# A change to a kernel

A Trainium2 kernel in raw Bass for eight cores. Each change is traced through the code before it is run; then its result is given, and at the end why.

## The inputs

From the reference program:

~~~python
D_MODEL = 2048
BATCH = 8
SEQ = 2048
DEPTH = 1
HEAD_DIM = 64
MIX_WIDTH = D_MODEL
DIFF_WIDTH = MIX_WIDTH // 2
DIFF_HEADS = DIFF_WIDTH // (2 * HEAD_DIM)
SWA_WIDTH = MIX_WIDTH - DIFF_WIDTH
SWA_Q_HEADS = SWA_WIDTH // HEAD_DIM
SWA_KV_HEADS = SWA_Q_HEADS // 4
SWA_GROUP = SWA_Q_HEADS // SWA_KV_HEADS
WINDOW = 128
Q_BLOCK = 128
D_FF = -(-8 * D_MODEL // (3 * 256)) * 256
RMS_EPS = 1e-5
DIFF_Q_COLS = DIFF_HEADS * 2 * HEAD_DIM
DIFF_K_COLS = DIFF_HEADS * 2 * HEAD_DIM
DIFF_V_COLS = DIFF_HEADS * 2 * HEAD_DIM
SWA_Q_COLS = SWA_Q_HEADS * HEAD_DIM
SWA_K_COLS = SWA_KV_HEADS * HEAD_DIM
SWA_V_COLS = SWA_KV_HEADS * HEAD_DIM
IN_COLS = DIFF_Q_COLS + DIFF_K_COLS + DIFF_V_COLS + SWA_Q_COLS + SWA_K_COLS + SWA_V_COLS
def setup_inputs(seed: int = 0) -> dict:
    key = jax.random.key(seed)
    ks = jax.random.split(key, 16)
    f32 = jnp.float32
    nrm = lambda k, shape, s: jax.random.normal(k, shape, f32) * s
    return {
        "x": nrm(ks[0], (BATCH, SEQ, D_MODEL), 1.0),
        "attn_norm_w": 1.0 + nrm(ks[1], (DEPTH, D_MODEL), 0.02),
        "w_in": nrm(ks[2], (DEPTH, D_MODEL, IN_COLS), D_MODEL ** -0.5),
        "lambda_q1": nrm(ks[3], (DEPTH, HEAD_DIM), 0.1),
        "lambda_k1": nrm(ks[4], (DEPTH, HEAD_DIM), 0.1),
        "lambda_q2": nrm(ks[5], (DEPTH, HEAD_DIM), 0.1),
        "lambda_k2": nrm(ks[6], (DEPTH, HEAD_DIM), 0.1),
        "subln_w": 1.0 + nrm(ks[7], (DEPTH, 2 * HEAD_DIM), 0.02),
        "sinks": nrm(ks[8], (DEPTH, SWA_Q_HEADS), 0.5),
        "w_out": nrm(ks[9], (DEPTH, MIX_WIDTH, D_MODEL), MIX_WIDTH ** -0.5),
        "ffn_norm_w": 1.0 + nrm(ks[10], (DEPTH, D_MODEL), 0.02),
        "w_gate": nrm(ks[11], (DEPTH, D_MODEL, D_FF), D_MODEL ** -0.5),
        "w_up": nrm(ks[12], (DEPTH, D_MODEL, D_FF), D_MODEL ** -0.5),
        "w_down": nrm(ks[13], (DEPTH, D_FF, D_MODEL), D_FF ** -0.5),
        "final_norm_w": 1.0 + nrm(ks[14], (D_MODEL,), 0.02),
    }
~~~

## The kernel

This version passes the check below. Parts that the changes do not touch are left out, as marked.

~~~python
import math
from dataclasses import dataclass, field
import numpy as np
import concourse.bass as bass
import concourse.mybir as mybir
from concourse.bass_utils import run_bass_kernel_spmd
F32 = mybir.dt.float32
BF16 = mybir.dt.bfloat16
AF = mybir.ActivationFunctionType
ALU = mybir.AluOpType
AX = mybir.AxisListType
S = 2048
D = 2048
NK = 16
GT = 512
EPS = 1e-5
LAMBDA_INIT = 0.8 - 0.6 * math.exp(-0.3 * 0)
SLOPE_D = [2.0 ** (-8.0 * (h + 1) / 8) for h in range(8)]
SLOPE_S = [2.0 ** (-8.0 * (h + 1) / 16) for h in range(16)]
NSLOT = 5
NOBF = 3
XAHEAD = 4
LAG = 2
THIRDS = [(0, 15), (15, 30), (30, 44)]
SPANS = [(t, 0, GT) for _ in range(2) for t in range(4)] + [(0, 0, GT), (1, 0, GT), (2, 0, GT), (3, 0, 256), (3, 256, GT)]
NSPAN = len(SPANS)
UNITS = ([("d", h) for h in range(7, 1, -1)] + [("w", c, i) for c in range(2) for i in range(4)]
         + [("d", 1), ("d", 0)])
KBUF = [0, 1, 0, 1, 0, 1] + [0] * 4 + [1] * 4 + [0, 1]
VBUF = [0, 0, 1, 1, 0, 0] + [1] * 8 + [0, 0]
VSET = {4: 2, 6: 4, 14: 3}
def heads_of(u):
    return [u[1], u[1]] if u[0] == "d" else [8 * u[1] + u[2], 8 * u[1] + 4 + u[2]]
def chunk_of(u):
    return u[1] if u[0] == "d" else 8 + 4 * u[1] + u[2]
def qk_columns():
    cols = [np.arange(128) + h * 128 for h in range(8)]
    cols += [np.arange(128) + 1024 + h * 128 for h in range(8)]
    for c in range(2):
        for i in range(4):
            a, b = 8 * c + i, 8 * c + 4 + i
            cols.append(np.concatenate([np.arange(64) + 3072 + a * 64, np.arange(64) + 3072 + b * 64]))
    cols += [np.arange(128) + 4096 + c * 128 for c in range(2)]
    return cols
def v_columns():
    cols = [np.concatenate([np.arange(128) + 2048 + h * 128 for h in (a, a - 1)]) for a in (7, 5, 3, 1)]
    return cols + [np.arange(256) + 4352]
def out_rows():
    rows = [np.arange(1024)]
    for c in range(2):
        for i in range(4):
            for hd in (8 * c + i, 8 * c + 4 + i):
                rows.append(1024 + hd * 64 + np.arange(64))
    return np.concatenate(rows)
@dataclass
class Dense:
# ... lines 57 to 62 left out
    cost: float = 1.0
    first: bool = False
    k0: int = 0
    bank: int = 0
    cols: tuple = (0, GT)
    sid: int = -1
    seq: int = 0
@dataclass
class Item:
# ... lines 72 to 75 left out
    masks: list
    first: bool = False
    last: bool = False
BIAS_G = [(h, dd) for h in range(7, 1, -1) for dd in range(-3, 13)]
BIAS_D = [(0, h, d) for h in (1, 0) for d in range(5)] + [(1, h, d) for h in range(16) for d in range(2)]
BIAS_AT = {("g",) + b: n for n, b in enumerate(BIAS_G)}
BIAS_AT.update({b: len(BIAS_G) + n for n, b in enumerate(BIAS_D)})
NBIAS = len(BIAS_AT)
def far(h, d):
    return d > 0 and SLOPE_D[h] * (128 * (d - 1) + 1) > 124.0
def items_of(u, g, job):
    T0 = 4 * g
    out = []
    if u[0] == "d" and u[1] >= 2:
        h = u[1]
        for kt in range(T0):
            nq = sum(not far(h, T0 + j - kt) for j in range(4))
            if nq:
                b = BIAS_AT["g", h, T0 - kt]
                out.append(Item(job, [(kt, 0, nq, 0)], [(0, nq * 128, (b, b))],
                                [(kt, q, q * 128) for q in range(nq)], []))
        b = [BIAS_AT["g", h, -j] for j in range(4)]
        out.append(Item(job, [(T0, 0, 4, 0)], [(0, 512, (b[0], b[0]))],
                        [(T0, q, q * 128) for q in range(4)], [(0, 1, "C")]))
        out.append(Item(job, [(T0 + 1, 1, 3, 0), (T0 + 3, 3, 1, 384)],
                        [(0, 384, (b[1], b[1])), (384, 128, (b[3], b[3]))],
                        [(T0 + 1, q, (q - 1) * 128) for q in (1, 2, 3)] + [(T0 + 3, 3, 384)],
                        [(0, 1, "C"), (384, 1, "C")]))
        out.append(Item(job, [(T0 + 2, 2, 2, 0)], [(0, 256, (b[2], b[2]))],
                        [(T0 + 2, q, (q - 2) * 128) for q in (2, 3)], [(0, 1, "C")]))
    else:
# ... lines 107 to 119 left out
class Plan:
    def __init__(self):
        self.steps = []
        self.groups = []
# ... lines 124 to 135 left out
    def step(self, *s):
        self.steps.append(s)
    def bank(self):
        b = self.banks[self.turn % len(self.banks)]
        self.turn += 1
        return b
    def piece(self, *p):
        self.pieces.append(p)
        self.piece_last.append(-1)
        r = len(self.pieces) - 1
        slot = r if r <= NSLOT else (r - 1) % NSLOT
        self.slot.append(slot)
        self.slot_turn.append(self.slot[:r].count(slot) + 1)
        return r
    def follower(self, r):
        return None if r == NSLOT else r + NSLOT + (1 if r < NSLOT else 0)
    def begin(self, grp):
        n = len(self.groups)
        self.groups.append(grp)
        grp.bank = self.bank()
        grp.first = any(self.piece_last[r] < 0 for r in grp.pieces)
        kind = {"o": "x2", "d": "x2"}.get(grp.kind, grp.kind)
        self.empty[kind] += 1
        grp.seq = self.empty[kind]
        for r in grp.pieces:
            self.piece_last[r] = n
        return n
    def projections(self, units):
# ... lines 164 to 177 left out
        return out
    def whole(self, grp, empty=True):
        n = self.begin(grp)
        self.step("mm", n, 0, grp.count)
        if empty:
            self.step("ev", n)
        self.release(n)
        return n
    def release(self, n):
        for r in self.groups[n].pieces:
            if r in self.final and self.final[r] == id(self.groups[n]):
                if self.follower(r) is not None:
                    self.step("ld", self.follower(r))
    def stretch(self, groups):
        assert not self.rest
        self.rest = groups
        for grp in groups:
            for r in grp.pieces:
                self.final[r] = id(grp)
# ... lines 197 to 212 left out
    def after_group(self):
        for f in self.hooks:
            f()
    def flush(self):
        self.fill(1e6)
        self.owed = 0.0
    def run_jobs(self, jobs, reserve):
        lists = []
        for (n, g) in jobs:
            j = len(self.jobs)
            its = items_of(UNITS[n], g, j)
            first = len(self.items) + sum(len(x) for x in lists)
            lists.append(its)
            self.jobs.append((n, g, first, first + len(its) - 1))
        total = sum(len(x) for x in lists)
        work = sum((grp.count - (self.done if i == 0 else 0)) * grp.cost for i, grp in enumerate(self.rest))
        each = max(0.0, work - reserve * len(jobs)) / total
        boundary = min(reserve, work / len(jobs))
        for its in lists:
            for it in its:
                self.items.append(it)
                i = len(self.items) - 1
                self.step("qk", i)
                if i >= 1 and self.items[i - 1].masks:
                    self.step("mk", i - 1)
                self.fill(each / 2)
                self.later()
                if i >= LAG:
                    self.pv(i - LAG, boundary)
                self.fill(each / 2)
                self.rest_of_output()
    def pv(self, i, boundary):
        if self.items[i].first:
            self.fill(boundary)
        self.step("pv", i)
        if self.items[i].last:
            j = self.items[i].job
            self.step("f1", j)
            self.half_done.append(j)
            self.due.append([1, j])
    def rest_of_output(self):
        while self.half_done:
            self.step("f1b", self.half_done.pop(0))
    def later(self):
        for d in list(self.due):
            d[0] -= 1
            if d[0] < 0:
                self.due.remove(d)
                self.step("f2", d[1])
                self.step("tr", d[1])
# ... lines 263 to 272 left out
        for _ in range(3):
            self.fill(3)
            self.later()
    def build(self):
        self.final = {}
        self.owed = 0.0
        self.due = []
        self.hooks = []
        self.half_done = []
        self.opening()
        self.banks, self.turn = [0, 1], 0
        nu = len(UNITS)
        for s in range(nu - 2):
            self.stretch(self.projections([s + 1]))
            self.run_jobs([(s, g) for g in range(4)], 12 if UNITS[s][0] == "d" else 6)
            self.flush()
        p = self.projections([nu - 1])
        self.stretch([p[4 * (i % 2) + i // 2] for i in range(8)])
        kept = self.rest[-2:]
        self.rest = self.rest[:-2]
        self.run_jobs([(nu - 2, g) for g in range(4)] + [(nu - 1, 0), (nu - 1, 1)], 6)
        self.flush()
        self.rest = kept
        self.run_jobs([(nu - 1, 2)], 12)
        self.flush()
        for d in range(XAHEAD):
            self.step("xa", d)
        self.outproj_a(nu)
        self.outproj_b()
        self.ffn(0)
        self.ffn(1)
    def opening(self):
        q, k = self.piece("wi", UNITS[0][1]), self.piece("wi", 8 + UNITS[0][1])
        v = [[self.piece("wv", a, half) for half in range(2)] for a in range(2)]
        for r in range(NSLOT + 1):
            self.step("ld", r)
        waiting = []
        for tg in range(4):
            gq, gk = Dense("q", UNITS[0][1], tg, [q]), Dense("k", 8 + UNITS[0][1], tg, [k])
            gv = [Dense("v", a, 2 * tg + i, v[a], 2 * a, count=32, cost=0.5) for a in range(2) for i in range(2)]
            if tg == 3:
                for grp in (gq, gk, gv[1], gv[3]):
                    for r in grp.pieces:
                        self.final[r] = id(grp)
            self.step("x", tg, 0)
            for n in waiting[:2]:
                self.step("ev", n)
            self.step("x", tg, 1)
            for n in waiting[2:]:
                self.step("ev", n)
            if tg == 0:
                waiting = [self.begin(gq), self.begin(gk)]
                for i in range(NK):
                    for n in waiting:
                        self.step("mm", n, i, i + 1)
                waiting.append(self.whole(gv[0], False))
                self.step("S", tg, self.bank())
                waiting.append(self.whole(gv[1], False))
                self.step("B", tg, self.bank())
                waiting += [self.whole(x, False) for x in gv[2:]]
            elif tg == 1:
                waiting = [self.whole(gq, False)]
                self.step("S", tg, self.bank())
                waiting.append(self.whole(gk, False))
                self.step("B", tg, self.bank())
                waiting += [self.whole(x, False) for x in gv]
            else:
                self.step("S", tg, self.bank())
                waiting = [self.whole(gq, False)]
                self.step("B", tg, self.bank())
                waiting += [self.whole(x, False) for x in [gk] + gv]
        for n in waiting:
            self.step("ev", n)
    def outproj_a(self, nu):
        while self.due:
            self.later()
        groups = []
        for d in range(NK):
            r = self.piece("wo", d)
            groups += [Dense("o", d, tg, [r], sid=4 + tg) for tg in range(2)]
        for grp in groups:
            for r in grp.pieces:
                self.final[r] = id(grp)
        self.hooks = [self.square_last, self.next_x]
        self.sums = []
        self.rest = groups[:12]
        self.run_jobs([(nu - 1, 3)], 12)
        self.drain()
        self.flush()
        self.banks = list(range(8))
        self.step("wide")
        self.rest = groups[12:]
        for _ in range(3):
            self.fill(8)
            self.later()
        self.flush()
        self.step("xb")
        self.sums_out()
        self.hooks = []
        assert not self.due
    def next_x(self):
        grp = self.groups[-1]
        if grp.tg == 1 and grp.a + XAHEAD < NK:
            self.step("xa", grp.a + XAHEAD)
    def square_last(self):
        grp = self.groups[-1]
        self.step("sq", grp.sid, grp.a)
        self.sums_out()
        if grp.a:
            self.sums.append((grp.sid, grp.a))
    def sums_out(self):
        while self.sums:
            self.step("ac", *self.sums.pop(0))
    def outproj_b(self):
        groups = []
        for d in range(NK):
            r = self.piece("wo", d)
            groups += [Dense("o", d, tg, [r], sid=4 + tg) for tg in (2, 3)]
        self.stretch(groups)
        h2 = [(tg, k) for tg in (0, 1) for k in range(NK)]
        for n in range(32):
            self.fill(16)
            self.square_last()
            if n in (1, 2):
                self.step("S", 4 + n - 1, self.bank())
            if n in (3, 4):
                self.step("B", 4 + n - 3, self.bank())
            for _ in range(2):
                if n >= 4 and h2 and (h2[0][0] == 0 or n >= 5):
                    self.step("h2", *h2.pop(0))
            if n >= 3:
                self.step("xl", n + 5)
        self.sums_out()
        assert not h2
    def ffn(self, half):
        tgs = (2 * half, 2 * half + 1)
        n = 0
        h2 = [(tg, k) for k in range(NK) for tg in (2, 3)] if half == 0 else []
        fo = [(8 + tg, d) for d in range(NK) for tg in (0, 1)] if half == 1 else []
        sid = 6 if half == 0 else 8
        for j in range(3):
            if half == 0:
                self.step("rl", j)
        count = 0
        for t, (f0, f1) in enumerate(THIRDS):
            for f in range(f0, f1):
                for kind in ("g", "u"):
                    r = self.piece("w" + kind, f)
                    self.final[r] = 0
                    pair = [Dense(kind, f, tg, [r]) for tg in tgs]
                    self.final[r] = id(pair[1])
                    for grp in pair:
                        self.whole(grp)
                        count += 1
                        if count in (2, 3):
                            self.step("S", sid + count - 2, self.bank())
                        if count in (5, 6):
                            self.step("B", sid + count - 5, self.bank())
                        if count > 6 and h2:
                            self.step("h2", *h2.pop(0))
                            if len(h2) >= 3:
                                self.step("rl", 32 - len(h2) + 2)
                        if count > 6 and fo:
                            self.step("fo", *fo.pop(0))
                            if len(fo) % 2 == 0:
                                self.step("xr", 15 - len(fo) // 2)
                if half == 1 and t == 2 and f % 2:
                    self.step("lw", (f - f0) // 2)
            self.sums = []
            if half == 1 and t == 2:
                self.last_third()
                break
            for d in range(NK):
                r = self.piece("wd", d, t)
                pair = [Dense("d", d, tg, [r], count=f1 - f0, k0=t, sid=8 + tg) for tg in tgs]
                self.final[r] = id(pair[1])
                for grp in pair:
                    self.whole(grp)
                    if t == 2:
                        self.square_last()
            self.sums_out()
    def last_third(self):
        for d in range(7, NK):
            self.step("lw", d)
        fo = []
        for sid in range(10, NSPAN):
            tg, c0, c1 = SPANS[sid]
            for d in range(NK):
                self.whole(Dense("d", d, tg, [], count=14, k0=2, cols=(c0, c1), sid=sid))
                self.square_last()
                if sid > 10 and d == 1:
                    self.step("S", sid - 1, self.bank())
                if sid > 10 and d == 3:
                    self.step("B", sid - 1, self.bank())
                    fo += [(sid - 1, x) for x in range(NK)]
                if fo:
                    self.step("fo", *fo.pop(0))
                if fo and sid == 12:
                    self.step("fo", *fo.pop(0))
            self.sums_out()
        for f in fo:
            self.step("fo", *f)
        self.step("S", NSPAN - 1, self.bank())
        self.step("B", NSPAN - 1, self.bank())
        for d in range(NK):
            self.step("fo", NSPAN - 1, d)
def build_nc():
    nc = bass.Bass("TRN2", target_bir_lowering=False)
    PE, ACT, DVE, POOL, SP = nc.tensor, nc.scalar, nc.vector, nc.gpsimd, nc.sync
    plan = Plan()
    steps, groups, items, jobs, pieces = plan.steps, plan.groups, plan.items, plan.jobs, plan.pieces
    def din(name, shape):
        return nc.dram_tensor(name, shape, F32, kind="ExternalInput").ap()
    xT = din("xT", [D, S])
    wi = din("wi", [26, 128, 2048])
    wv = din("wv", [5, 2, 128, 2048])
    wo = din("wo", [16, 128, 2048])
    wg = din("wg", [44, 128, 2048])
    wu = din("wu", [44, 128, 2048])
    wd = din("wd", [16, 128, 44 * 128])
    params = din("params", [128, 448])
    out = nc.dram_tensor("out", [D, S], F32, kind="ExternalOutput").ap()
    x2s = nc.dram_tensor("x2s", [32, 128, GT], F32, kind="Internal").ap()
# ... lines 496 to 502 left out
    def at(name, shape, dt, offset):
        return nc.alloc_sbuf_tensor_at(name, shape, dt, offset=offset)
    hT = at("hT", [128, NK, S], BF16, at_a)
    X2 = at("X2", [128, NK, 1024], F32, at_a)
    stage = [at(f"stage{i}", [128, NK, GT], F32, at_b + i * 32768) for i in range(2)]
    OB = at("OB", [128, NK, S], BF16, at_b)
    Qb = [at(f"Q{i}", [128, S], BF16, at_c + i * 4096) for i in range(2)]
    Kb = [at(f"K{i}", [128, S], BF16, at_c + 8192 + i * 4096) for i in range(2)]
    Vd = [at(f"Vd{i}", [128, 16, 2, 130], BF16, at_c + 16384 + i * 8448) for i in range(2)]
    Vs = at("Vs", [128, 16, 4, 66], BF16, at_c + 16384 + 8448)
    pT = at("pT", [128, 3, 2, GT], BF16, at_c + 33280)
    ost = at("ost", [128, 4, 128], F32, at_c + 39424)
    sqo = at("sqo", [128, 4, 128], F32, at_c + 41472)
    obf = at("obf", [128, NOBF, 4, 128], BF16, at_c + 43520)
    sq_in = at("sq_in", [128, 3, GT], F32, at_c + 33280)
    acc_in = [at(f"acc_in{i}", [128, GT], F32, at_c + 39424 + i * 2048) for i in range(2)]
    sqr = at("sqr", [128, 2, GT], F32, at_c)
    sg = at("sg", [128, 2, GT], F32, at_c + 4096)
    act = at("act", [128, 15, 1024], BF16, at_c + 8192)
    XS = at("XS", [128, 8, GT], F32, at_c + 16384)
    RS = at("RS", [128, 3, GT], F32, at_c + 39424)
    rbc = at("rbc", [128, 4, GT], F32, at_e)
    wr = at("wr", [128, NSLOT, 2048], BF16, at_d)
    wx = at("wx", [128, 2048], BF16, at_c + 4096)
    place = {"at": at_f}
    def const(name, shape, dt):
        n = 2 if dt == BF16 else 4
        for q in shape[1:]:
            n *= q
        t = at(name, shape, dt, place["at"])
        place["at"] += (n + 31) // 32 * 32
        return t
# ... lines 535 to 561 left out
    ps = nc.alloc_psum_tensor("ps", [128, 8, GT], F32)
    def sem(name):
        return nc.alloc_semaphore(name)
# ... lines 565 to 567 left out
    s_w = [sem(f"s_w{i}") for i in range(NSLOT + 1)]
    s_wl = [sem(f"s_wl{d}") for d in range(NK)]
    s_xa = [sem(f"s_xa{d}") for d in range(NK)]
    s_xl = [sem(f"s_xl{i}") for i in range(8)]
    s_xt = [sem(f"s_xt{i}") for i in range(8)]
    s_rl = [sem(f"s_rl{i}") for i in range(3)]
    s_st = [sem(f"s_st{d}") for d in range(NK)]
    s_sl = sem("s_sl")
    s_dg = sem("s_dg")
    s_qk = sem("s_qk")
    s_pv = sem("s_pv")
    s_tr = [sem(f"s_tr{i}") for i in range(NOBF)]
    s_S, s_B = sem("s_S"), sem("s_B")
    s_sq = sem("s_sq")
    s_rb = sem("s_rb")
    s_vev = sem("s_vev")
    s_exp = sem("s_exp")
# ... lines 585 to 587 left out
    s_v = sem("s_v")
    s_qke = sem("s_qke")
    s_msk = sem("s_msk")
    s_dch = sem("s_dch")
    s_fr = sem("s_fr")
    s_vq = sem("s_vq")
    s_obf = sem("s_obf")
    s_x2 = sem("s_x2")
    s_h2 = sem("s_h2")
    s_glu = sem("s_glu")
    s_fo = sem("s_fo")
    s_rs = sem("s_rs")
    s_rq = sem("s_rq")
    s_von = sem("s_von")
    exp_end, mk_end, diff_seq = [], [], {}
    ne = nm = 0
    for it in items:
        e = []
        for m in range(2):
            ne += len(it.exps)
            e.append(ne)
        exp_end.append(e)
        nm += 1 if it.masks else 0
        mk_end.append(nm)
    for j, (n, g, a, b) in enumerate(jobs):
        if UNITS[n][0] == "d":
            diff_seq[j] = len(diff_seq) + 1
    ac_done = [15, 30, 45, 60, 90, 90, 120, 120, 150, 150, 165, 180, 195]
    n_sum = {"q": s_qke, "k": s_qke, "v": s_vev, "o": s_x2, "d": s_x2, "g": s_sil, "u": s_glu}
    seq = {"q": 0, "v": 0, "o": 0, "g": 0, "u": 0}
    qk_ready, v_ready, x2_at = {}, {}, {}
    for s in steps:
        if s[0] == "ev":
            grp = groups[s[1]]
            kind = {"k": "q", "d": "o"}.get(grp.kind, grp.kind)
            seq[kind] += 1
            grp.seq = seq[kind]
            if kind == "q":
                qk_ready[grp.kind, grp.a, grp.tg] = grp.seq
            if grp.kind == "o" or grp.kind == "d" and grp.k0 == 2:
                x2_at[grp.sid, grp.a] = grp.seq
            if kind == "v":
                v_ready[grp.a, grp.tg] = grp.seq
    last_of = {}
    for i, it in enumerate(items):
        for (kt, q, col) in it.blocks:
            last_of[it.job, q] = i
    def q_row(u):
        return u[1] if u[0] == "d" else 16 + 4 * u[1] + u[2]
    def k_row(u):
        return 8 + u[1] if u[0] == "d" else 24 + u[1]
    def v_set(u):
        return (7 - u[1]) // 2 if u[0] == "d" else 4
    def v_block(n, kt, m):
        u = UNITS[n]
        if u[0] == "d":
            return Vd[VBUF[n]][:, kt, 1 - u[1] % 2, :]
        return Vs[:, kt, 2 * u[1] + m, :]
    def pv_place(n, m, q):
        if UNITS[n][0] == "w":
            return 5 + m, q * 66
        return (5 + m, q * 130) if q < 3 else (7, m * 130)
    def tile_of(tg, d, c0=0, c1=GT):
        return X2[:, d, tg % 2 * GT + c0:tg % 2 * GT + c1]
    def acc_of(sid):
        tg, c0, c1 = SPANS[sid]
        return acc_in[tg % 2][:] if sid < 4 else rbc[:, 2 + tg % 2, c0:c1]
    def rbc_of(sid):
        tg, c0, c1 = SPANS[sid]
        return rbc[:, tg if sid < 4 else tg % 2, c0:c1]
    def kept(d, f):
        return OB[:, d % 8 * 2 + f // 7, d // 8 * 1024 + f % 7 * 128:d // 8 * 1024 + (f % 7 + 1) * 128]
    def score_bank(i, m):
        return 2 + (2 * i + m) % 3
    def slot(r):
        s = plan.slot[r]
        return wr[:, s, :] if s < NSLOT else wx[:]
    def turned(j):
        return s_tr[j % NOBF], 64 * (j // NOBF + 1)
    def pe_program():
        freed = [None] * 8
        st = {"x2": 0, "glu": 0, "third": -1}
        def take(b, sem_, value):
            if freed[b] is not None:
                PE.wait_ge(*freed[b])
            freed[b] = (sem_, value)
        def inputs(n, grp, i):
            if grp.kind == "q" and grp.unit == 0:
                PE.wait_ge(s_hT, grp.tg * 16 + i + 1)
            if grp.kind == "o" and i == 0 and grp.a == 0:
                last_j = len(jobs) - 4 + grp.tg
                for j in range(last_j - NOBF + 1, last_j + 1):
                    PE.wait_ge(*turned(j))
            if grp.kind == "g" and i == 0 and grp.a == 0:
                PE.wait_ge(s_h2, 16 * (grp.tg + 1) if grp.tg < 2 else 64)
            if grp.kind == "d" and i == 0 and st["third"] != (grp.tg // 2, grp.k0):
                PE.wait_ge(s_glu, st["glu"] - 2)
            if grp.kind == "d" and i == grp.count - 1 and st["third"] != (grp.tg // 2, grp.k0):
                PE.wait_ge(s_glu, st["glu"])
                st["third"] = (grp.tg // 2, grp.k0)
        def dense(n, a, b):
            grp = groups[n]
            if a == 0:
                take(grp.bank, n_sum[grp.kind], grp.seq)
                if not grp.pieces and grp.sid == 10:
                    PE.wait_ge(s_wl[grp.a], 32)
                if grp.first:
# ... lines 695 to 716 left out
        def scores(i):
# ... lines 718 to 720 left out
            if it.first:
                PE.wait_ge(s_qke, max(qk_ready["q", q_row(u), g], qk_ready["k", k_row(u), g]))
            if i >= 1:
                PE.wait_ge(s_exp, exp_end[i - 1][0])
# ... lines 725 to 727 left out
            for x, (kt, q0, nq, col) in enumerate(it.mms):
                for m in range(2):
                    r = slice(m * 64, (m + 1) * 64)
                    c = (4 * g + q0) * 128
                    ins = PE.matmul(out=ps[:, score_bank(i, m), col:col + nq * 128],
                                    lhsT=Kb[KBUF[n]][r, kt * 128:(kt + 1) * 128],
                                    rhs=Qb[n % 2][r, c:c + nq * 128], start=True, stop=True)
                    if x == len(it.mms) - 1:
                        ins.then_inc(s_qk, 1)
        def values(i):
# ... lines 738 to 740 left out
            if it.first:
# ... lines 742 to 747 left out
                st["opened"] = set()
                if u[0] == "w" and jobs[it.job - 1][0] != n and UNITS[n - 1][0] == "d":
                    PE.wait_ge(s_von, 3)
            if it.masks:
# ... lines 752 to 754 left out
            for x, (kt, q, col) in enumerate(it.blocks):
                for m in range(2):
                    b, c = pv_place(n, m, q)
                    v = v_block(n, kt, m)
                    w = 130 if u[0] == "d" else 66
                    ins = PE.matmul(out=ps[:, b, c:c + w], lhsT=pT[:, i % 3, m, col:col + 128], rhs=v,
                                    start=b not in st["opened"], stop=last_of[it.job, q] == i, skip_group_check=True)
                    st["opened"].add(b)
            ins.then_inc(s_pv, 1)
        def sums(sid, b):
            acc = acc_of(sid)
            n = (SPANS[sid][2] - SPANS[sid][1]) // 128
            take(b, s_v, sid + 1)
            PE.wait_ge(s_ac, ac_done[sid])
            for j in range(n):
                ins = PE.matmul(out=ps[:, b, j:j + 1], lhsT=acc[:, j * 128:(j + 1) * 128], rhs=ones[:, 0:1],
                                start=(j == 0), stop=True, skip_group_check=True)
            ins.then_inc(s_S, 1)
        def spread(sid, b):
            take(b, s_rb, sid + 1)
            PE.wait_ge(s_rs, sid + 1)
            for j in range((SPANS[sid][2] - SPANS[sid][1]) // 128):
                ins = PE.matmul(out=ps[:, b, j * 128:(j + 1) * 128],
                                lhsT=rst[:, sid, j:j + 1].broadcast_to([128, 128]), rhs=identf[:],
                                start=(j == 0), stop=True, skip_group_check=True)
            ins.then_inc(s_B, 1)
        PE.wait_ge(s_set_pool, 12)
        PE.wait_ge(s_von, 2)
        for s in steps:
            if s[0] == "wide":
                for b in (2, 3, 4):
                    freed[b] = (s_exp, exp_end[-1][1])
                for b in (5, 6, 7):
                    freed[b] = (s_fr, len(jobs))
            if s[0] == "mm":
                dense(*s[1:])
            elif s[0] == "qk":
                scores(s[1])
            elif s[0] == "pv":
                values(s[1])
            elif s[0] == "S":
                sums(*s[1:])
            elif s[0] == "B":
                spread(*s[1:])
    def act_program():
        st = {"ring": 0}
        def exps(i):
            it = items[i]
            if i == 0:
                ACT.wait_ge(s_ac, 60)
            if i >= 3:
                ACT.wait_ge(s_pv, i - 2)
            for m in range(2):
                ACT.wait_ge(s_qk, 2 * i + m + 1)
                for (col, nc_, b) in it.exps:
                    ACT.activation(out=pT[:, i % 3, m, col:col + nc_], in_=ps[:, score_bank(i, m), col:col + nc_],
                                   func=AF.Exp, scale=0.125, bias=bias[:, b[m]:b[m] + 1]).then_inc(s_exp, 1)
        def square(sid, k, src):
            if k == 0:
                if sid >= 2:
                    ACT.wait_ge(s_S, min(sid - 1, 10))
                dst = acc_of(sid)
            else:
                r = st["ring"]
                st["ring"] += 1
                n = 3 if sid < 4 else 2
                if r >= n:
                    ACT.wait_ge(s_ac, r - n + 1)
                dst = sq_in[:, r % 3, :] if sid < 4 else sqr[:, r % 2, SPANS[sid][1]:SPANS[sid][2]]
            ACT.activation(out=dst, in_=src, func=AF.Square).then_inc(s_sq, 1)
        def empty(n):
            grp = groups[n]
            if grp.kind == "v":
                ACT.wait_ge(s_dg, n + 1)
                if grp.a < 2:
                    ACT.wait_ge(s_rs, grp.tg // 2 + 1)
                for j in range(2):
                    t = 2 * grp.tg + j
                    src = ps[:, grp.bank, j * 256:(j + 1) * 256]
                    if grp.a < 4:
                        dst, src = Vd[VBUF[grp.unit]][:, t, :, 0:128], src.rearrange("p (h e) -> p h e", h=2)
                    else:
                        dst, src = Vs[:, t, :, 0:64], src.rearrange("p (h e) -> p h e", h=4)
                    ins = ACT.activation(out=dst, in_=src, func=AF.Copy, scale=rst[:, t // 4, t % 4:t % 4 + 1])
                ins.then_inc(s_vev, 1)
            elif grp.kind == "g":
                ACT.wait_ge(s_dg, n + 1)
                if grp.seq > 2:
                    ACT.wait_ge(s_glu, grp.seq - 2)
                ACT.activation(out=sg[:, (grp.seq - 1) % 2, :], in_=ps[:, grp.bank, :],
                               func=AF.Silu).then_inc(s_sil, 1)
        def constants():
            ACT.wait_ge(s_set_dve, 4)
            ACT.activation(out=lsm[:, 2:4], in_=lsm[:, 0:2], func=AF.Exp).then_inc(s_set_act, 1)
            ACT.wait_ge(s_set_pool, 12)
            for h in range(16):
                ACT.activation(out=sinkp[:, h:h + 1], in_=Td[:, 0:1], func=AF.Exp, scale=SLOPE_S[h],
                               bias=sinkbc[:, h:h + 1]).then_inc(s_set_act, 1)
        for s in steps:
            if s[0] == "x":
                for k in range(8 * s[2], 8 * s[2] + 8):
                    if k % 4 == 0:
                        ACT.wait_ge(s_x[s[1] % 2][k // 4], 16 * (s[1] // 2 + 1))
                    square(s[1], k, stage[s[1] % 2][:, k, :])
                if s[1:] == (0, 1):
                    constants()
            elif s[0] == "qk":
                exps(s[1])
            elif s[0] == "ev":
                empty(s[1])
            elif s[0] == "sq":
                sid, d = s[1:]
                tg, c0, c1 = SPANS[sid]
                ACT.wait_ge(s_x2, x2_at[sid, d])
                square(sid, d, XS[:, (2 * d + tg - 2) % 8, :] if sid in (6, 7) else tile_of(tg, d, c0, c1))
            elif s[0] == "B":
                sid, b = s[1:]
                ACT.wait_ge(s_B, sid + 1)
                if sid in (4, 5):
                    ACT.wait_ge(s_qke, 104)
                elif sid in (6, 7):
                    ACT.wait_ge(s_h2, 32)
                elif sid in (8, 9):
                    ACT.wait_ge(s_h2, 64)
                elif sid >= 10:
                    ACT.wait_ge(s_fo, 32)
                ACT.activation(out=rbc_of(sid), in_=ps[:, b, 0:SPANS[sid][2] - SPANS[sid][1]],
                               func=AF.Copy).then_inc(s_rb, 1)
    def dve_program():
        st = {"sq": 0, "ac": 0, "dch": 0, "h2": 0, "x2": {}}
        sq_at = {}
        def chained(ins):
            ins.then_inc(s_dch, 1)
            st["dch"] += 1
        def add_square(sid, k):
            DVE.wait_ge(s_sq, sq_at[sid, k])
            if st["ac"]:
                DVE.wait_ge(s_ac, st["ac"])
            r = st["ac"]
            acc = acc_of(sid)
            src = sq_in[:, r % 3, :] if sid < 4 else sqr[:, r % 2, SPANS[sid][1]:SPANS[sid][2]]
            st["ac"] += 1
            DVE.tensor_tensor(out=acc, in0=acc, in1=src, op=ALU.add).then_inc(s_ac, 1)
        def prepare(tg, half):
            for k in range(8 * half, 8 * half + 8):
                if k % 4 == 0:
                    DVE.wait_ge(s_x[tg % 2][k // 4], 16 * (tg // 2 + 1))
                DVE.tensor_scalar(out=hT[:, k, tg * GT:(tg + 1) * GT], in0=stage[tg % 2][:, k, :],
                                  scalar1=nw[:, 0, k:k + 1], scalar2=None, op0=ALU.mult).then_inc(s_hT, 1)
                st["sq"] += 1
                sq_at[tg, k] = st["sq"]
                if k >= 2 and (tg or k < 8):
                    add_square(tg, k - 1)
            if half:
                for k in range(NK - 1 if tg else 7, NK):
                    add_square(tg, k)
        def empty(n):
            grp = groups[n]
            if grp.kind in ("v", "g"):
                return
            src = ps[:, grp.bank, grp.cols[0]:grp.cols[1]]
            if grp.kind in ("q", "k"):
                if grp.unit == 0:
                    DVE.wait_ge(s_rb, grp.tg + 1)
                DVE.wait_ge(s_dg, n + 1)
                dst = Qb[grp.unit % 2] if grp.kind == "q" else Kb[KBUF[grp.unit]]
                DVE.tensor_tensor(out=dst[:, grp.tg * GT:(grp.tg + 1) * GT], in0=src, in1=rbc[:, grp.tg, :],
                                  op=ALU.mult).then_inc(s_qke, 1)
            elif grp.kind == "u":
                if grp.seq == 1:
                    for i in range(8):
                        DVE.wait_ge(s_xt[i], 64)
                DVE.wait_ge(s_sil, grp.seq)
                DVE.wait_ge(s_dg, n + 1)
                f = grp.a - THIRDS[grp.a // 15][0]
                DVE.tensor_tensor(out=act[:, f, grp.tg % 2 * GT:(grp.tg % 2 + 1) * GT],
                                  in0=sg[:, (grp.seq - 1) % 2, :], in1=src, op=ALU.mult).then_inc(s_glu, 1)
            else:
                if grp.kind == "o" and grp.tg >= 2:
                    j = 2 * grp.a + grp.tg - 2
                    DVE.wait_ge(s_xl[j % 8], 16 * (j // 8 + 1))
                    dst = XS[:, j % 8, :]
                else:
                    dst = tile_of(grp.tg, grp.a, *grp.cols)
                    before = st["x2"].get((grp.tg, grp.a))
                    if before:
                        DVE.wait_ge(s_x2, before)
                    else:
                        DVE.wait_ge(s_xa[grp.a], 16 if grp.tg < 2 else 32)
                    st["x2"][grp.tg, grp.a] = grp.seq
                DVE.wait_ge(s_dg, n + 1)
                DVE.tensor_tensor(out=dst, in0=src, in1=dst, op=ALU.add).then_inc(s_x2, 1)
# ... lines 947 to 961 left out
        def diff_output(j, last):
            DVE.wait_ge(s_pv, last + 1)
            o5 = ps[:, 5, 0:390].rearrange("p (q e) -> p q e", e=130)
            o6 = ps[:, 6, 0:390].rearrange("p (q e) -> p q e", e=130)
            o7 = ps[:, 7, 0:260].rearrange("p (m e) -> p m e", e=130)
            chained(DVE.reciprocal(out=rr[:, 1, 0:3], in_=o6[:, :, 128]))
            chained(DVE.reciprocal(out=rr[:, :, 3], in_=o7[:, :, 128]))
# ... lines 969 to 981 left out
        def head_squares(j):
            DVE.wait_ge(s_fr, j + 1)
            chained(DVE.tensor_tensor(out=sqo[:], in0=ost[:], in1=ost[:], op=ALU.mult))
            DVE.wait_ge(s_dch, st["dch"])
            chained(DVE.tensor_reduce(out=ssq[:], in_=sqo[:], axis=AX.X, op=ALU.add))
            DVE.wait_ge(s_dch, st["dch"])
            DVE.tensor_scalar(out=vq[:], in0=ssq[:], scalar1=1.0 / 128, scalar2=EPS, op0=ALU.mult,
                              op1=ALU.add).then_inc(s_vq, 1)
# ... lines 990 to 1004 left out
        def normalised(j):
            DVE.wait_ge(s_rq, diff_seq[j])
            if j >= NOBF:
                DVE.wait_ge(*turned(j - NOBF))
            for q in range(4):
                ins = DVE.scalar_tensor_tensor(out=obf[:, j % NOBF, q, :], in0=ost[:, q, :], scalar=rq[:, q:q + 1],
                                               in1=sublnbc, op0=ALU.mult, op1=ALU.mult)
            ins.then_inc(s_obf, 1)
        def ffn_input(tg, k):
            if tg < 2:
                if k == 0:
                    DVE.wait_ge(s_rb, 4 + tg + 1)
                    DVE.wait_ge(s_x2, 32)
                src = tile_of(tg, k)
            else:
                j = 2 * k + tg - 2
                if j == 0:
                    DVE.wait_ge(s_rb, 8)
                DVE.wait_ge(s_rl[j % 3], 16 * (j // 3 + 1))
                src = RS[:, j % 3, :]
            DVE.scalar_tensor_tensor(out=OB[:, k, tg * GT:(tg + 1) * GT], in0=src, scalar=nw[:, 1, k:k + 1],
                                     in1=rbc[:, tg % 2, :], op0=ALU.mult, op1=ALU.mult).then_inc(s_h2, 1)
        def final(sid, d):
            tg, c0, c1 = SPANS[sid]
            if d == 0:
                DVE.wait_ge(s_rb, sid + 1)
            DVE.wait_ge(s_x2, x2_at[sid, d])
            dst = tile_of(tg, d, c0, c1)
            DVE.scalar_tensor_tensor(out=dst, in0=dst, scalar=nw[:, 2, d:d + 1], in1=rbc_of(sid),
                                     op0=ALU.mult, op1=ALU.mult).then_inc(s_fo, 1)
        def constants():
            DVE.wait_ge(s_par, 16)
            DVE.tensor_tensor(out=lam4[:, 0, :], in0=lam4[:, 0, :], in1=lam4[:, 1, :], op=ALU.mult).then_inc(s_set_dve, 1)
            DVE.tensor_tensor(out=lam4[:, 2, :], in0=lam4[:, 2, :], in1=lam4[:, 3, :], op=ALU.mult).then_inc(s_set_dve, 1)
            DVE.wait_ge(s_set_dve, 2)
            DVE.tensor_reduce(out=lsm[:, 0:1], in_=lam4[:, 0, :], axis=AX.X, op=ALU.add).then_inc(s_set_dve, 1)
            DVE.tensor_reduce(out=lsm[:, 1:2], in_=lam4[:, 2, :], axis=AX.X, op=ALU.add).then_inc(s_set_dve, 1)
            DVE.wait_ge(s_set_pool, 12)
            for h in range(7, 1, -1):
                b = BIAS_AT["g", h, -3]
                DVE.tensor_scalar(out=bias[:, b:b + 16], in0=Tg[:], scalar1=SLOPE_D[h], scalar2=None,
                                  op0=ALU.mult).then_inc(s_set_dve, 1)
            for h in (1, 0):
                b = BIAS_AT[0, h, 0]
                DVE.tensor_scalar(out=bias[:, b:b + 5], in0=Td[:], scalar1=SLOPE_D[h], scalar2=None,
                                  op0=ALU.mult).then_inc(s_set_dve, 1)
            for h in range(16):
                b = BIAS_AT[1, h, 0]
                DVE.tensor_scalar(out=bias[:, b:b + 2], in0=Td[:, 0:2], scalar1=SLOPE_S[h], scalar2=None,
                                  op0=ALU.mult).then_inc(s_set_dve, 1)
            DVE.wait_ge(s_set_act, 1)
            DVE.tensor_tensor(out=lsm[:, 4:5], in0=lsm[:, 3:4], in1=lsm[:, 2:3], op=ALU.subtract).then_inc(s_set_dve, 1)
            DVE.tensor_scalar(out=sublnbc, in0=sublnbc, scalar1=1.0 - LAMBDA_INIT, scalar2=None,
                              op0=ALU.mult).then_inc(s_set_dve, 1)
            DVE.wait_ge(s_set_dve, 30)
            DVE.tensor_scalar(out=nlam[:], in0=lsm[:, 4:5], scalar1=-LAMBDA_INIT, scalar2=None,
                              op0=ALU.add).then_inc(s_set_dve, 1)
            DVE.wait_ge(s_set_dve, 31)
            DVE.wait_ge(s_set_act, 17)
# ... lines 1064 to 1102 left out
        def made(ins):
            ins.then_inc(s_set_pool, 1)
            st["set"] += 1
        def selected(tile, op, fill, base_, pattern, cm):
            POOL.wait_ge(s_set_pool, st["set"])
            made(POOL.affine_select(out=tile[:], in_=tile[:], compare_op=op, fill=fill, base=base_, pattern=pattern,
                                    channel_multiplier=cm))
        def source(name, a, *more):
            if name == "wi":
                return wi[a], 2048
            if name == "wv":
                return wv[a, more[0]], 2048
            if name == "wd":
                f0, f1 = THIRDS[more[0]]
                return wd[a][:, f0 * 128:f1 * 128], (f1 - f0) * 128
            return {"wo": wo, "wg": wg, "wu": wu}[name][a], 2048
        def load(r):
            if r >= len(pieces):
                return
            if r > NSLOT:
                POOL.wait_ge(s_dg, plan.piece_last[before[r]] + 1)
            src, n = source(*pieces[r])
            POOL.dma_start(out=slot(r)[:, 0:n], in_=src).then_inc(s_w[plan.slot[r]], 16)
        def load_kept(d):
            if d == 0:
                POOL.wait_ge(s_dg, last_in[0] + 1)
            if d == 8:
                POOL.wait_ge(s_dg, last_in[1] + 1)
            for h in range(2):
                f0 = (THIRDS[2][0] + 7 * h) * 128
                c = d // 8 * 1024
                POOL.dma_start(out=OB[:, d % 8 * 2 + h, c:c + 896], in_=wd[d][:, f0:f0 + 896]).then_inc(s_wl[d], 16)
        before = {plan.follower(r): r for r in range(len(pieces))}
# ... lines 1136 to 1178 left out
    def sp_program():
        st = {"fo": 0, "sq": 64}
        sq_at = {}
        def x_load(tg):
            if tg == 1:
                SP.wait_ge(s_w[3], 16)
            if tg >= 2:
                SP.wait_ge(s_hT, 16 * (tg - 1))
                SP.wait_ge(s_sq, 16 * (tg - 1))
            for q in range(4):
                SP.dma_start(out=stage[tg % 2][:, 4 * q:4 * q + 4, :],
                             in_=xT_k[:, 4 * q:4 * q + 4, tg * GT:(tg + 1) * GT]).then_inc(s_x[tg % 2][q], 16)
        def second_half_x(j):
            d, tg = j // 2, 2 + j % 2
            if j >= 8:
                SP.wait_ge(s_xt[j % 8], 16 * (j // 8))
                SP.wait_ge(s_sq, sq_at[(j - 8) // 2, 2 + j % 2])
            SP.dma_start(out=XS[:, j % 8, :],
                         in_=xT[d * 128:(d + 1) * 128, tg * GT:(tg + 1) * GT]).then_inc(s_xl[j % 8], 16)
        SP.dma_start(out=par[:], in_=params).then_inc(s_par, 16)
        x_load(0)
        for tg in range(1, 4):
            x_load(tg)
        for s in steps:
# ... lines 1203 to 1233 left out
            elif s[0] == "rl":
# ... lines 1235 to 1238 left out
                else:
                    SP.wait_ge(s_h2, 32 + j - 2)
                SP.dma_start(out=RS[:, j % 3, :], in_=x2s[j]).then_inc(s_rl[j % 3], 16)
            elif s[0] == "fo":
                sid, d = s[1:]
                tg, c0, c1 = SPANS[sid]
                st["fo"] += 1
                SP.wait_ge(s_fo, st["fo"])
                SP.dma_start(out=out[d * 128:(d + 1) * 128, tg * GT + c0:tg * GT + c1],
                             in_=tile_of(tg, d, c0, c1)).then_inc(s_st[d] if sid < 10 else s_sl, 16)
# ... lines 1249 to 1262 left out
_NC_CACHE = {}
def kernel(x, attn_norm_w, w_in, lambda_q1, lambda_k1, lambda_q2, lambda_k2, subln_w, sinks, w_out,
# ... lines 1265 to 1268 left out
    def by_column(w, cols):
        return w[:, cols].reshape(-1, 128, len(cols)).transpose(1, 0, 2).reshape(128, -1)
# ... lines 1271 to 1273 left out
    shared = {
# ... lines 1275 to 1280 left out
        "params": f(np.concatenate([w.reshape(16, 128).T for w in norms] + [np.tile(v, (128, 1)) for v in small], axis=1)),
# ... lines 1282 to 1289 left out
~~~

## The check

Each version is built for the chip and then run in the instruction-level simulator with its race detector on. The run must end, and the outputs must be finite and agree with the reference within bounds. A version can fail by a data race, a semaphore race, a deadlock, NaN or inf, wrong values, a read of memory that it has not written, or a refusal by the build. The simulator fills memory that was never written with NaN and refuses most reads of bytes that still belong to an earlier tile.

## Change 1, to the kernel above

~~~diff
--- before.py
+++ after.py
@@ -22,7 +22,8 @@
 XAHEAD = 4
 LAG = 2
 THIRDS = [(0, 15), (15, 30), (30, 44)]
-SPANS = [(t, 0, GT) for _ in range(2) for t in range(4)] + [(0, 0, GT), (1, 0, GT), (2, 0, GT), (3, 0, 256), (3, 256, GT)]
+SPANS = [(t, 0, GT) for _ in range(2) for t in range(4)] + [(0, 0, GT), (1, 0, GT), (2, 0, GT),
+                                                           (3, 0, 256), (3, 256, 384), (3, 384, GT)]
 NSPAN = len(SPANS)
 UNITS = ([("d", h) for h in range(7, 1, -1)] + [("w", c, i) for c in range(2) for i in range(4)]
          + [("d", 1), ("d", 0)])
@@ -295,8 +296,6 @@
         self.rest = kept
         self.run_jobs([(nu - 1, 2)], 12)
         self.flush()
-        for d in range(XAHEAD):
-            self.step("xa", d)
         self.outproj_a(nu)
         self.outproj_b()
         self.ffn(0)
@@ -315,41 +314,36 @@
                     for r in grp.pieces:
                         self.final[r] = id(grp)
             self.step("x", tg, 0)
+            if tg:
+                self.step("rb", tg - 1)
             for n in waiting[:2]:
                 self.step("ev", n)
             self.step("x", tg, 1)
             for n in waiting[2:]:
                 self.step("ev", n)
-            if tg == 0:
-                waiting = [self.begin(gq), self.begin(gk)]
-                for i in range(NK):
-                    for n in waiting:
-                        self.step("mm", n, i, i + 1)
-                waiting.append(self.whole(gv[0], False))
-                self.step("S", tg, self.bank())
-                waiting.append(self.whole(gv[1], False))
-                self.step("B", tg, self.bank())
-                waiting += [self.whole(x, False) for x in gv[2:]]
-            elif tg == 1:
-                waiting = [self.whole(gq, False)]
-                self.step("S", tg, self.bank())
-                waiting.append(self.whole(gk, False))
-                self.step("B", tg, self.bank())
-                waiting += [self.whole(x, False) for x in gv]
-            else:
-                self.step("S", tg, self.bank())
-                waiting = [self.whole(gq, False)]
-                self.step("B", tg, self.bank())
-                waiting += [self.whole(x, False) for x in [gk] + gv]
+            waiting = [self.begin(gq), self.begin(gk)]
+            for i in range(NK):
+                for n in waiting:
+                    self.step("mm", n, i, i + 1)
+            waiting.append(self.whole(gv[0], False))
+            self.step("S", tg, self.bank())
+            waiting.append(self.whole(gv[1], False))
+            self.step("B", tg, self.bank())
+            waiting += [self.whole(x, False) for x in gv[2:]]
+        self.step("rb", 3)
         for n in waiting:
             self.step("ev", n)
     def outproj_a(self, nu):
+        self.step("xa", 0)
         while self.due:
             self.later()
+        for d in range(1, XAHEAD):
+            self.step("xa", d)
         groups = []
         for d in range(NK):
             r = self.piece("wo", d)
             groups += [Dense("o", d, tg, [r], sid=4 + tg) for tg in range(2)]
+        groups[1], groups[2] = groups[2], groups[1]
         for grp in groups:
             for r in grp.pieces:
                 self.final[r] = id(grp)
@@ -467,7 +461,7 @@
                     fo += [(sid - 1, x) for x in range(NK)]
                 if fo:
                     self.step("fo", *fo.pop(0))
-                if fo and sid == 12:
+                if fo and sid >= 12:
                     self.step("fo", *fo.pop(0))
             self.sums_out()
         for f in fo:
@@ -612,7 +606,7 @@
     for j, (n, g, a, b) in enumerate(jobs):
         if UNITS[n][0] == "d":
             diff_seq[j] = len(diff_seq) + 1
-    ac_done = [15, 30, 45, 60, 90, 90, 120, 120, 150, 150, 165, 180, 195]
+    ac_done = [15, 30, 45, 60, 90, 90, 120, 120, 150, 150, 165, 180, 195, 210]
     n_sum = {"q": s_qke, "k": s_qke, "v": s_vev, "o": s_x2, "d": s_x2, "g": s_sil, "u": s_glu}
     seq = {"q": 0, "v": 0, "o": 0, "g": 0, "u": 0}
     qk_ready, v_ready, x2_at = {}, {}, {}
@@ -798,6 +792,7 @@
                 spread(*s[1:])
     def act_program():
         st = {"ring": 0}
+        b_at = {}
         def exps(i):
             it = items[i]
             if i == 0:
@@ -843,6 +838,18 @@
                     ACT.wait_ge(s_glu, grp.seq - 2)
                 ACT.activation(out=sg[:, (grp.seq - 1) % 2, :], in_=ps[:, grp.bank, :],
                                func=AF.Silu).then_inc(s_sil, 1)
+        def rstd_out(sid):
+            ACT.wait_ge(s_B, sid + 1)
+            if sid in (4, 5):
+                ACT.wait_ge(s_qke, 104)
+            elif sid in (6, 7):
+                ACT.wait_ge(s_h2, 32)
+            elif sid in (8, 9):
+                ACT.wait_ge(s_h2, 64)
+            elif sid >= 10:
+                ACT.wait_ge(s_fo, 32)
+            ACT.activation(out=rbc_of(sid), in_=ps[:, b_at[sid], 0:SPANS[sid][2] - SPANS[sid][1]],
+                           func=AF.Copy).then_inc(s_rb, 1)
         def constants():
             ACT.wait_ge(s_set_dve, 4)
             ACT.activation(out=lsm[:, 2:4], in_=lsm[:, 0:2], func=AF.Exp).then_inc(s_set_act, 1)
@@ -868,18 +875,11 @@
                 ACT.wait_ge(s_x2, x2_at[sid, d])
                 square(sid, d, XS[:, (2 * d + tg - 2) % 8, :] if sid in (6, 7) else tile_of(tg, d, c0, c1))
             elif s[0] == "B":
-                sid, b = s[1:]
-                ACT.wait_ge(s_B, sid + 1)
-                if sid in (4, 5):
-                    ACT.wait_ge(s_qke, 104)
-                elif sid in (6, 7):
-                    ACT.wait_ge(s_h2, 32)
-                elif sid in (8, 9):
-                    ACT.wait_ge(s_h2, 64)
-                elif sid >= 10:
-                    ACT.wait_ge(s_fo, 32)
-                ACT.activation(out=rbc_of(sid), in_=ps[:, b, 0:SPANS[sid][2] - SPANS[sid][1]],
-                               func=AF.Copy).then_inc(s_rb, 1)
+                b_at[s[1]] = s[2]
+                if s[1] >= 4:
+                    rstd_out(s[1])
+            elif s[0] == "rb":
+                rstd_out(s[1])
     def dve_program():
         st = {"sq": 0, "ac": 0, "dch": 0, "h2": 0, "x2": {}}
         sq_at = {}
@@ -903,10 +903,10 @@
                                   scalar1=nw[:, 0, k:k + 1], scalar2=None, op0=ALU.mult).then_inc(s_hT, 1)
                 st["sq"] += 1
                 sq_at[tg, k] = st["sq"]
-                if k >= 2 and (tg or k < 8):
+                if 2 <= k < 8:
                     add_square(tg, k - 1)
             if half:
-                for k in range(NK - 1 if tg else 7, NK):
+                for k in range(7, NK):
                     add_square(tg, k)
         def empty(n):
             grp = groups[n]
~~~

### Trace

1. Hunks in order.
   - `SPANS` gets one more entry: sid 11 = (3,0,256), sid 12 = (3,256,384), sid 13 = (3,384,512). NSPAN goes from 13 to 14.
   - `build` drops the early `xa` steps. `outproj_a` now emits `xa` 0 before the due work and 1..3 after it, and swaps `groups[1]` and `groups[2]`.
   - `opening` uses one order for all four tg, with q and k interleaved by `begin` plus single `mm` steps. New `rb` steps follow `x(tg,0)`, and one follows the loop.
   - `last_third` pops two `fo` for sid >= 12.
   - `ac_done` gains 210.
   - ACT: the rbc write moves into `rstd_out`, run at `rb` for sid < 4 and at `B` otherwise. It uses `b_at`.
   - DVE `prepare`: adds 7..15 come after the second half for every tg.

2. The new spans. `acc_of` gives `rbc[:, 3, 256:384]` for sid 12 and `rbc[:, 3, 384:512]` for sid 13. The previous reader of those columns is the sums of sid 9. The guard `ACT.wait_ge(s_S, min(sid - 1, 10))` gives 10 for both, and s_S = 10 means that the sums of sid 9 have ended. `rbc_of` gives `rbc[:, 1, ...]` with disjoint columns; sid 9's users end at `s_fo` 32, which `rstd_out` waits for. Each span has 15 adds, so sids 10..13 end at 165, 180, 195, 210, which matches the list. The `rst` shape and the final wait on `s_sl` are in lines left out.

3. The `fo` queue. During sid 11, 16 entries come in at d=3 and 13 leave by d=15. Sid 12 takes two at d=0 and the third at d=1, then receives sid 11's 16 at d=3 and empties them at two per d by d=10. Sid 13 does the same with sid 12's entries. `DVE.wait_ge(s_rb, sid + 1)` at d=0 comes after `B` in step order. ACT writes rbc in increasing sid, so the counts agree.

4. ACT, DVE and PE in the opening: can the later `rb` close a cycle? For tg=1, ACT squares x(1,0), then waits `s_B >= 1`. PE's spread(0) needs `s_rs >= 1`. DVE produces that at step S(0), which precedes x(1,0) in its program and needs `s_S >= 1`. PE's sums(0) needs `s_ac >= 15`, finished in DVE's x(0,1). DVE then runs x(1,0) with adds 1..6, fed by ACT's squares 0..7 before `rb`. ACT's square 7 is r=21 and needs `s_ac >= 19`, i.e. adds 1..4 of tg 1, which DVE issues in that half. DVE's q evacuation waits `s_rb >= 1`, met by the `rb` before it. No cycle appears here.

5. The DVE reordering. In half 1, DVE writes eight hT chunks before adding 7..15. Those chunks wait only for `s_x`. ACT's square k=10 waits on the ring of three, and DVE reaches the adds without needing ACT first. For tg=2, `x_load` waits `s_hT >= 16` and `s_sq >= 16`, both from tg 0. The ring order r and the add order remain equal, so the slots agree.

6. Piece releases in the opening. Pieces are q=0, k=1, v=2,3 and 4,5. The slots are 0..4 in `wr`, and piece 5 sits in `wx`. At tg==3 the code still sets `self.final[r] = id(grp)` for gq, gk, gv[1] and gv[3]. The only place that reads `final` is `release`, which emits `self.step("ld", self.follower(r))`. In the printed code `release` is called by `whole`, after its own group.

   Before the change, tg 3 ran `waiting = [self.whole(gq, False)]` and `self.whole(x, False) for x in [gk] + gv`. So q's release emitted `ld` of `follower(0)` = 0+5+1 = 6, and k's emitted `ld` 7.

   After it, tg 3 runs `waiting = [self.begin(gq), self.begin(gk)]` and then `self.step("mm", n, i, i + 1)`. Neither `begin` nor `step` calls `release`. At tg 0 that omission was harmless, because `final` was set only at tg 3.

7. What still gets loaded? gv[1] via `whole` releases pieces 2 and 3: `ld` 8 and 9. gv[3] releases 4 and 5: `ld` 10, and none for 5 since `follower(5)` is None. `for r in range(NSLOT + 1)` loaded 0..5. Loads 6 and 7 are therefore emitted by no printed line. Can `fill` make up for it? Its body is left out, but it works on `self.rest`, filled by `stretch` with the groups of later units; gq and gk of the opening are never put there.

   The `ld` of 6 could only come from a release keyed to piece 0. After the opening, piece 0 belongs to no new group.

8. The consequence. The first `stretch(self.projections([s + 1]))` with s=0 makes the pieces of unit ("d", 6), the next ones numbered from 6. By `slot = ... (r - 1) % NSLOT`, piece 6 goes to slot 0 with `slot_turn` 2, and piece 7 to slot 1 with turn 2.

   Each load adds 16 to `s_w[plan.slot[r]]`. Slot 0 has had one load, so `s_w[0]` stays at 16, while its second turn means 32. The next load into slot 0 would be piece 11 = follower(6). `load(11)` waits `s_dg >= plan.piece_last[before[11]] + 1`, which is the end of piece 6's own last group.

   The exact line of PE's weight wait in `dense` is left out, after `if grp.first:`. `slot_turn` and the per-slot `s_w` leave a wait for the second turn as its evident use. PE then waits for a load that needs PE to have finished. ACT, DVE and SP stop behind it.

9. Remaining places. In `outproj_a` the swap gives the order (0,tg0), (1,tg0), (0,tg1), (1,tg1). `final` of piece d=0 becomes the tg 1 group, still its last use, and that of d=1 its tg 1 group. The turned-block wait sits on `grp.a == 0`, which comes first for each tg. The waits behind `xa` are in SP lines left out. The new bank turns put S(3) and B(3) on other banks if the opening rotates over eight; the guards of the first scores and values are left out.

10. Weighing. The span split and the deferred rbc write close on the printed waits. The lost `release` for gq and gk at tg 3 is certain on every schedule, because the step list is fixed when it is built. Its effect is met at the first projection of the second unit: weights 6 and 7 never arrive, and the tensor queue waits on `s_w[0]`. Were that hidden wait absent, PE's weight reads would not be ordered after the loads and the outcome would be a data race, a less likely one. The forecast is a hang.

Verdict before the run: it deadlocks (chance of passing: 4 in 100).

### Result

The version deadlocked.

~~~text
DeadlockException: Deadlock detected!
simulate(): machine quiescent with 5 timeline(s) still parked — deadlock:
  Core 0: ACT waits for PE, PE waits for PL, PL waits for DVE, DVE waits for ACT.
  Core 0: ACT is stuck at I-18864 (EventSemaphore, just before kernel.py:805): s_qk (Sem187) is 2 and must be >= 3. PE I-881 (Matmult, kernel.py:726) would add 1, but comes 6 instructions after I-875, where PE is stuck; 611 more instructions would add to it.
  Core 0: PE is stuck at I-875 (EventSemaphore, just before kernel.py:704): s_w0 (Sem112) is 16 and must be >= 32. PL I-25757 (DMACopy, kernel.py:1125) would add 16, but comes 5 instructions after I-25752, where PL is stuck; 62 more instructions would add to it.
  Core 0: PL is stuck at I-25752 (EventSemaphore, just before kernel.py:1175): s_vq (Sem206) is 0 and must be >= 1. DVE I-21905 (TensorScalarPtr, kernel.py:988) would add 1, but comes 25 instructions after I-21880, where DVE is stuck; 31 more instructions would add to it.
  Core 0: DVE is stuck at I-21880 (EventSemaphore, just before kernel.py:959): s_exp (Sem197) is 2 and must be >= 6. ACT I-18865 (Activation, kernel.py:805) would add 1, but comes 1 instruction after I-18864, where ACT is stuck; 659 more instructions would add to it.
  Core 0: SP is stuck at I-26520 (EventSemaphore, just before kernel.py:1221): s_obf (Sem207) is 0 and must be >= 1. DVE I-21912 (TensorScalarPtr, kernel.py:1010) would add 1, but comes 32 instructions after I-21880, where DVE is stuck; 31 more instructions would add to it.
~~~

## Trying a fix

Step 7 found it: at tg 3 no release reaches the `begin` groups, so `ld` 6 and 7 vanish. PE's `s_w0` at 16, needing 32, is piece 6 in slot 0. The repair must release both groups after their last `mm`; no other printed `begin` caller omits this.

~~~diff
--- before.py
+++ after.py
@@ -326,4 +326,6 @@
                 for n in waiting:
                     self.step("mm", n, i, i + 1)
+            for n in waiting:
+                self.release(n)
             waiting.append(self.whole(gv[0], False))
             self.step("S", tg, self.bank())
~~~

At tg 3 `final` names both groups, so `ld` 6 and `ld` 7 return, in order, before the releases of the v groups; at tg 0 to 2 `final` is empty and nothing is emitted. Each load waits on `s_dg` for its piece's last group, already issued on PE. The remaining risk lies in the later, unreached parts: the `rst` width and `s_sl` total for 14 spans and the waits behind `xa` rest on left-out lines. These likely follow NSPAN. Chance of passing: 82 in 100.

The patched version passed the check.

The run confirms that the two releases are enough to pass; the patched version was not run on a chip. It cures the fault: `ld` 6 and 7 are issued again, with no added wait, and nothing of change 1 is given up. Both now follow the interleaved pair. That the `rst` width, the `s_sl` total and the waits behind `xa` fit 14 spans was a guess at left-out lines; the pass bears it out as far as the check reaches. No other printed place needs mending.

## Why change 1 failed

The rule is one load per slot turn: a wait for a slot's next turn can be met only if the step list holds the load that raises its count. It comes from `slot_turn`, `load` and the message. Before the change, `whole` protected these lines, since it ends with `release`. A chip would be expected to hang too: the Trainium skill's page on debugging hangs names unsatisfiable semaphore waits as a cause of hangs.

The trace in hindsight. Steps 6 and 7 decided it, and their follower numbers 6 and 7 recount correctly.

Step 8 rested on an inferred weight wait in the left-out part of `dense`; the message bears it out. It named the `s_dg` wait of `load(11)` as what closes the ring. That wait is in the code, but Pool parked earlier, on `s_vq`.

Step 4 partly rested on DVE's left-out step loop, and step 7 on the unseen body of `fill`. Step 4 also states that DVE produces `s_rs`, which no printed line shows; Pool may do it, as the message has Pool waiting on `s_vq` and `normalised` has DVE waiting on `s_rq`. The patched version keeps the span split, the later `rb`, the reordered adds, the swapped groups and the bank turns, so its pass shows that together they close no cycle in the check, the bank question of step 9 included. The message, with `s_w0` left at 16, settles the doubt about `fill`. No second fault showed.

To carry over. When a schedule replaces a helper such as `whole` by its inner steps, check each side effect the helper also had. Here the dropped one was the `release` that queues the next load into the freed weight slot, needed only on the last pass, where `final` is set.
